# A change to a kernel

A Trainium2 kernel in raw Bass. Each change is traced through the code before it is run; then its result is given, and at the end why.

## The inputs

From the reference program:

~~~python
D_MODEL = 1024
BATCH = 1
SEQ = 512
DEPTH = 2
N_MIXERS = 2
N_HGRN_LAYERS = (DEPTH + 1) // 2
N_DSA_LAYERS = DEPTH // 2
HGRN_EXPAND = 128
HGRN_HEADS = D_MODEL // HGRN_EXPAND
HGRN_DK = HGRN_EXPAND
HGRN_DV = D_MODEL // HGRN_HEADS
HGRN_CHUNK = 32
ATT_HEADS = 16
ATT_HEAD_DIM = D_MODEL // ATT_HEADS
ATT_KV_HEADS = 2
ATT_GROUP = ATT_HEADS // ATT_KV_HEADS
IDX_HEADS = 8
IDX_HEAD_DIM = 64
TOPK_MAX = 256
Q_BLOCK = 128
DSA_SPLITS = (ATT_HEADS * ATT_HEAD_DIM, ATT_KV_HEADS * ATT_HEAD_DIM, ATT_KV_HEADS * ATT_HEAD_DIM,
              IDX_HEADS * IDX_HEAD_DIM, IDX_HEAD_DIM, IDX_HEADS)
DSA_IN_WIDTH = sum(DSA_SPLITS)
REL_BUCKETS = 32
REL_MAX_DIST = 128
D_FF = 2816
CONV_WIDTH = 3
EPS = 1e-6
NEG_BIG = -1e30
TINY = 1e-30
N_MIXERS_2 = 3
GRID_W = 64
N_HEADS = 16
HEAD_DIM = D_MODEL // N_HEADS
N_KV_HEADS = 4
ROPE_THETA = 10000.0
HY_ORDER = 2
HY_EMB_DIM = 33
HY_FILTER_WIDTH = 64
HY_FAST_DECAY = 0.3
HY_SLOW_DECAY = 1.5
HY_TARGET = 1e-2
S5_GROUP = 16
def setup_inputs(seed=0):
    out = dict(first_inputs(seed))
    for name, value in second_inputs(seed + 1).items():
        if name != "x":
            out[name + "_2"] = value
    return out
def setup_inputs(seed=0):
    import zlib
    import numpy as np
    out = dict(_drawn_inputs(seed))
    spreads = {}
    factors = {'rel_bias': 4.501,
     'ffn_conv_b': 3.834,
     'norm1_g_2': 4.652,
     'norm2_g_2': 6.547,
     'final_g_2': 2.957,
     'attn_q_gain_2': 8.0,
     'attn_k_gain_2': 8.0,
     'hy_conv_b_2': 4.749,
     'hy_f_b1_2': 4.105,
     'hy_f_b2_2': 3.017,
     'hy_f_freq_2': 8.0,
     'ffn_conv_b_2': 8.0}
    for name, (base, spread) in spreads.items():
        noise = np.random.default_rng([zlib.crc32(name.encode()), seed]).standard_normal(out[name].shape)
        drawn = base * np.exp(spread * noise) if base else spread * noise
        out[name] = __import__('jax').numpy.asarray(drawn.astype(out[name].dtype))
    for name, factor in factors.items():
        out[name] = (out[name] * factor).astype(out[name].dtype)
    return out
~~~

## The kernel

This version passes the check below. Parts that the changes do not touch are left out, as marked.

~~~python
import math
from contextlib import ExitStack
import numpy as np
import concourse.bass as bass
from concourse import mybir
F = mybir.dt.float32
R = mybir.dt.float32r
ALU = mybir.AluOpType
ACTF = mybir.ActivationFunctionType
AX_X = mybir.AxisListType.X
MUL, ADD, SUB = ALU.mult, ALU.add, ALU.subtract
L = 512
D = 1024
NT = D // 128
# ... lines 15 to 17 left out
EPS = 1e-6
# ... lines 19 to 24 left out
GROUPS = ((0, 4), (4, 8), (8, 11))
ACT_RING = 10
NE, NADA = 4, 7
STAT, OTHER, OB, HB = 7, 3, 3, 7
# ... lines 29 to 46 left out
ADA = {0: (0, 0, 6), 1: (0, 6, 6), 2: (1, 0, 12)}
# ... lines 48 to 55 left out
    at = 0
# ... lines 57 to 66 left out
def shape_constants():
# ... lines 68 to 89 left out
    c["sin"] = np.sin(ang).astype(f32)[:, pair].T
    perm = np.zeros((128, 128), f32)
    i = np.arange(0, 128, 2)
# ... lines 93 to 100 stand in the diff
    fr = np.linspace(1e-4, 15, 16, dtype=f32)
    a2 = (w[:, None] * fr[None, :]).astype(f32)
    z = np.concatenate([tl[:, None], np.cos(a2), -np.sin(a2)], axis=1).astype(f32)
# ... lines 104 to 117 left out
    def then_inc(self, sem, by):
        return self
# ... lines 120 to 124 left out
    def wait_ge(self, sem, value):
        if self.e is not None and self.seen.get(sem, 0) < value:
            self.seen[sem] = value
            self.e.wait_ge(sem, value)
    @property
    def matmul(self):
        return self.e.matmul if self.e else nothing
# ... lines 132 to 135 left out
    def activation(self):
        return self.e.activation if self.e else nothing
# ... lines 138 to 144 left out
    def tensor_tensor(self):
        return self.e.tensor_tensor if self.e else nothing
# ... lines 147 to 150 left out
    def scalar_tensor_tensor(self):
        return self.e.scalar_tensor_tensor if self.e else nothing
# ... lines 153 to 159 left out
    def reciprocal(self):
        return self.e.reciprocal if self.e else nothing
# ... lines 162 to 171 left out
    def memset(self):
        return self.e.memset if self.e else nothing
# ... lines 174 to 180 left out
    def mark(self, name, *events, by=1):
        self.total[name] = self.total.get(name, 0) + by
        for event in events:
            self.value[event] = (name, self.total[name])
        self.newest[name.split("_")[0]] = (name, self.total[name])
        return (self.handles[name] if self.handles else None), by
    def end(self, engine, stage):
        self.value["end", stage, engine] = self.newest[engine]
    def at(self, *event):
        if self.counted is None:
            return None, 0
        name, value = self.counted[event]
        return self.handles[name], value
# ... lines 194 to 199 left out
        placed, at = [], 0
# ... lines 201 to 203 left out
        items.append(dict(key=key, parts=placed, kt=parts[0].shape[1], n=at, i=len(items)))
# ... lines 205 to 264 left out
def build(nc, A, out):
    ctx = ExitStack()
    with ctx:
        names = [0]
        def sb(shape, dt=F, stack=ctx):
            names[0] += 1
            return stack.enter_context(nc.sbuf_tensor(f"sb{names[0]}", list(shape), dt))
        ps = [ctx.enter_context(nc.psum_tensor(f"ps{b}", [128, 512], F)) for b in range(8)]
# ... lines 273 to 278 left out
        ident, ones = sb([128, 128]), sb([128, 128])
        quad = sb([128, 4, L])
        sq, ht = ([quad[:, 2 * i + n, :] for n in range(2)] for i in range(2))
        rb = [sb([128, L]) for _ in range(2)]
        eps, warm = sb([128, 1]), sb([128, 1])
# ... lines 284 to 287 left out
        g1c = sb([128, 8])
# ... lines 289 to 326 left out
        with ExitStack() as st:
            T = Memory()
            T.q = sb([128, 8, L], stack=st)
# ... lines 330 to 336 stand in the diff
            T.PT = [sb([128, 4, L], stack=st), quad]
            T.mx, T.nm, T.sm, T.rs = (sb([128, 8], stack=st) for _ in range(4))
# ... lines 339 to 350 left out
        def v(name, i=0, n=1):
            a, m = VEC[name]
            assert i + n <= m
            return vec[:, a + i:a + i + n]
# ... lines 355 to 373 left out
        def conv_weights(n):
            if n in (0, 1):
                wt = lambda tap, tile: v("cw0", 132 * n + 44 * tap + tile)
                bias = lambda tile: v("cb0", 44 * n + tile)
# ... lines 378 to 394 left out
        mark, at = signals.mark, signals.at
        def pe_program(pe):
            mark, at, end = signals.mark, signals.at, signals.end
            freed = [None] * 8
# ... lines 399 to 414 left out
            def project(sem, key, banks, done, then, tile=None, ready=None, rows=None, cols=(0, 1)):
# ... lines 416 to 423 left out
                for k in rows:
                    for event in ready(k):
                        pe.wait_ge(*at(*event))
                    for j in cols:
                        bk = banks[j]
                        c = slice(128 * j, 128 * j + 128)
                        last = k == it["kt"] - 1
                        m = product(ps[bk][:, :], [((a[:, k, c], b[:, k, c]), tile(k))], k == 0, last)
                        if last:
                            m.then_inc(*mark(sem, done[j], *([("used", key)] if j == 1 else [])))
                            freed[bk] = then[j]
            def project_tokens(key, c0, n, o, tt, ready):
                a, b = w_views(items[key])
                wait_weights(key)
                c = slice(128 * tt, 128 * tt + 128)
                for k in range(NT):
                    for event in ready(k):
# ... lines 441 to 449 stand in the diff
                    for i in ((0, 1) if gain else (0,)):
# ... lines 451 to 457 stand in the diff
                    then = [[("x", r, 2 * n + i)] for i in range(2)]
                    if stats and n == 3:
                        project(sem, keys[n], banks[n % 2], names, then, tile=tile, ready=ready, cols=(0,))
                        squared(4)
                        squared(5)
                        project(sem, keys[n], banks[n % 2], names, then, tile=tile, ready=ready, cols=(1,))
                    else:
                        project(sem, keys[n], banks[n % 2], names, then, tile=tile, ready=ready)
# ... lines 466 to 471 left out
            def begin():
                pe.wait_ge(*at("onehot"))
                pe.wait_ge(*at("rel_bias"))
                for i in range(2):
                    pe.matmul(ps[5 + i][0:16, 0:320], relb[:, :], oh[:, 320 * i:320 * i + 320], start=True, stop=True).then_inc(
                        *mark("pe_begin", ("bias_mm", i)))
                    freed[5 + i] = [("bias", i)]
                pe.wait_ge(*at("ones"))
                pe.wait_ge(*at("ident"))
# ... lines 481 to 487 stand in the diff
                    b = j % 4
# ... lines 489 to 494 left out
            def hgrn():
# ... lines 496 to 515 left out
                def head(h, rows):
# ... lines 517 to 540 left out
                def values(h):
# ... lines 542 to 558 left out
                    m.then_inc(*mark("pe_hgrn", ("o_mm", h)))
                    freed[OB] = [("o", h)]
# ... lines 561 to 567 stand in the diff
                for h in range(8):
                    for i, n in enumerate(ORDER):
                        if h < 7 and i < NT:
                            head(h + 1, (i,))
                        scores(h, n, LEVEL_BANKS[n_level % 4])
# ... lines 573 to 580 stand in the diff
            def ffn(n):
                stage, sem = f"ffn{n}", "pe_ffn"
                ready = lambda k: [("h", stage, k, "hi"), ("h", stage, k, "lo")]
                done, turns = [0], [0]
                r0 = {0: 2, 1: 6, 2: 11, 3: 15}[n]
                def ada_finish(upto):
                    for b in range(done[0], upto):
                        wait_bank(6)
                        pe.wait_ge(*at("ada", n, 8 * b + 7))
                        for i in range(4):
                            c = 4 * b + i
                            m = pe.matmul(ps[6][:, c:c + 1], acc[b % 2][:, 128 * i:128 * i + 128], ones[:, 0:1], start=True, stop=True,
                                          skip_group_check=True)
# ... lines 594 to 600 left out
                def down(gi):
                    q0, q1 = GROUPS[gi]
                    t0 = 2 * q0
                    last = gi == len(GROUPS) - 1
                    residual(sem, r0 + gi, [(stage, "down", gi, j) for j in range(4)], ((0, 1), (4, 5)),
                             lambda k: [("a", n, t0 + k, "hi"), ("a", n, t0 + k, "lo")],
                             tile=lambda k: (N.ah[:, (t0 + k) % ACT_RING, :], N.al[:, (t0 + k) % ACT_RING, :]),
                             stats=last, gain=n == 1)
# ... lines 609 to 624 left out
            def attend(stage, logits, value, M):
                units = UNITS[stage]
                n, sem = len(units), f"pe_{stage}"
                def turn(u):
                    keys = units[u][2]
                    for e in range(2):
                        b = TBANK[e]
                        pe.wait_ge(*at("scaled", stage, u, e))
                        wait_bank(b)
                        for s in range(keys // 128):
                            c = slice(128 * s, 128 * s + 128)
                            m = pe.transpose(ps[b][:, c], M.P[2 * (u % 4) + e][:, c], ident[:, :])
                        m.then_inc(*mark(sem, ("turned", stage, u, e)))
                        freed[b] = [("pt", stage, u, e)]
# ... lines 639 to 664 left out
            def dsa():
# ... lines 666 to 725 left out
                residual("pe_dsa", 5, [("dsa", "out", j) for j in range(4)], ((2, 3), (4, 5)),
# ... lines 727 to 753 stand in the diff
                    turn([2 * g, 2 * g + 1])
                for tt in range(4):
                    b = tt % 2
                    wait_bank(b)
                    project_tokens(("attn", "v"), 0, 256, ps[b][:, 0:256], tt, ready).then_inc(
                        *mark("pe_attn", ("av_mm", tt), *([("used", ("attn", "v"))] if tt == 3 else [])))
                    freed[b] = [("av", tt)]
                for c in range(4):
# ... lines 762 to 767 stand in the diff
                    pe.wait_ge(*at("rot", 4 + j))
                    pe.wait_ge(*at("rot", 3))
# ... lines 770 to 781 left out
            def hyena():
# ... lines 783 to 845 left out
                def invert(i):
                    wait_weights(("hy", "iv"))
                    for ft in range(2):
                        pe.wait_ge(*at("y", i, ft, "hi"))
                        pe.wait_ge(*at("y", i, ft, "lo"))
                        for ct in range(2):
# ... lines 852 to 854 left out
                            for half, (qc, qs) in enumerate(((0, 3), (2, 1))):
                                pairs = [((Y.yh[:, ft, q, cs], Y.yl[:, ft, q, cs]),
                                          (ivh[:, ft, 256 * g:256 * g + 256], ivl[:, ft, 256 * g:256 * g + 256]))
                                         for q, g in ((qc, half), (qs, 2 + half))]
                                m = product(ps[b][:, 256 * half:256 * half + 256], pairs, ft == 0 and half == 0, ft == 1,
                                            skip_group_check=True)
# ... lines 861 to 892 left out
                residual("pe_hy", 14, [("hy", "out", j) for j in range(4)], ((2, 3), (4, 5)),
# ... lines 894 to 899 stand in the diff
                        wait_bank(b)
                        for i in range(4):
                            j = 4 * half + i
                            pe.wait_ge(*at("x", 18, j))
                            m = pe.transpose(ps[b][:, 128 * i:128 * i + 128], x[:, j, 128 * tt:128 * tt + 128], ident[:, :])
                        m.then_inc(*mark("pe_end", ("out_turned", tt, half)))
# ... lines 906 to 926 stand in the diff
            mark, at, end = signals.mark, signals.at, signals.end
            def fence(stage):
                for eng in ("pe", "act", "dve", "pool"):
                    act.wait_ge(*at("end", stage, eng))
            def split(number):
# ... lines 932 to 939 left out
                    act.wait_ge(*at("used", by_number[it["before"]]["key"]))
# ... lines 941 to 951 stand in the diff
                    if shift is None:
                        act.wait_ge(*at("t", stage, j))
                        m = act.activation(hh[:, j, :], t[:, :], ACTF.Copy)
                    else:
                        act.wait_ge(*at("t", stage, j))
                        m = act.activation(hh[:, j, :], t[:, :], ACTF.Identity, bias=mod[:, shift + j:shift + j + 1])
# ... lines 958 to 969 stand in the diff
                    dst = (ht if i else sq)[j % 2]
                    if j >= 2:
                        act.wait_ge(*at("sq_used", r, i, j - 2))
                    act.activation(dst[:, :], x[:, j, :], ACTF.Square, scale=g).then_inc(*mark("act_sq", ("sq", r, i, j)))
# ... lines 974 to 980 left out
            def begin():
                act.dma_start(oh[:, :], A["c_onehot"]).then_inc(*mark("ld_onehot", ("onehot",), by=16))
                act.dma_start(relb[:, :], A["rel_bias"]).then_inc(*mark("ld_relb", ("rel_bias",), by=16))
                act.dma_start(vec[:, :], A["vec"]).then_inc(*mark("ld_vec", ("vec",), by=16))
# ... lines 985 to 991 stand in the diff
                        act.wait_ge(*at("sq0_used", j - 2))
                    act.activation(sq[j % 2][:, :], x[:, j, :], ACTF.Square).then_inc(*mark("act_begin", ("sq0", j)))
                    if j == 3:
                        split(0)
            def hgrn():
                fence("begin")
                act.wait_ge(*at("lb", 0))
                act.activation(lbt[:, 1, :], lbt[:, 0, :], ACTF.Exp).then_inc(*mark("act_hgrn", ("lb", 1)))
# ... lines 1000 to 1011 left out
                def head_inputs(h):
# ... lines 1013 to 1019 left out
                    act.activation(H.K[i][:, :], ps[0][:, :], ACTF.Sigmoid, scale=-1.0).then_inc(*mark("act_hgrn", ("k_raw", h)))
                    act.wait_ge(*at("q_mm", h))
                    act.copy(H.Q[i][:, :], ps[1][:, :]).then_inc(*mark("act_hgrn", ("q", h)))
                    act.wait_ge(*at("lb", 5))
# ... lines 1024 to 1030 stand in the diff
                        act.wait_ge(*at("far_used", h - 1))
                    dst, src = (H.SO[:, 0:512], slice(0, 512)) if n == 8 else (H.SO[:, 512:768], slice(0, 256))
# ... lines 1033 to 1035 left out
                for h in range(8):
# ... lines 1037 to 1045 left out
                    if h >= 2:
                        act.wait_ge(*at("o2_sum", h - 2))
                    act.activation(sq[i][:, :], ps[OB][:, :], ACTF.Square).then_inc(*mark("act_hgrn", ("o2", h)))
                    if h >= 2:
                        act.wait_ge(*at("m_o", h - 2))
                    else:
                        act.wait_ge(*at("h", "hgrn", 6 + h, "lo"))
                    act.activation(ht[i][:, :], ps[OB][:, :], ACTF.Copy, scale=v("gate_norm")).then_inc(*mark("act_hgrn", ("o", h)))
# ... lines 1054 to 1059 stand in the diff
                residual(1, [("hgrn", "out", j) for j in range(4)])
                end("act", "hgrn")
            def ada_load(n, slot):
                if n not in ADA:
                    return
                layer, b0, blocks = ADA[n]
                steps = 8 * blocks // ADA_SLOTS
                first = 0 if slot == 0 else min(steps * (slot - 1) + NADA, 8 * blocks)
# ... lines 1068 to 1073 left out
            def ffn(n, before):
# ... lines 1075 to 1080 left out
                def conv(cv, tile, b, dst, name):
                    wt, bias = cv
# ... lines 1083 to 1140 left out
            def dsa(before):
# ... lines 1142 to 1179 left out
                for c in range(4):
                    for i in range(2):
                        j, b = 2 * c + i, ((0, 1) if c % 2 else (2, 3))[i]
                        act.wait_ge(*at("dq_mm", j))
                        act.activation(S.q[:, j, :], ps[b][:, :], ACTF.Copy, scale=0.125).then_inc(*mark("act_dsa", ("dq", j)))
                    ahead(("dsa", "q", c))
                def soften(u, e):
# ... lines 1187 to 1191 left out
                    act.activation(P, P, ACTF.Exp, bias=S.nm[:, c:c + 1], scale=1.0, accum_out=S.sm[:, c:c + 1]).then_inc(
                        *mark("act_dsa", ("exp", "dsa", u, e)))
                attend("dsa", S, soften)
# ... lines 1195 to 1210 stand in the diff
                waiting = []
                def rotate(n, b, gain):
# ... lines 1213 to 1216 left out
                    act.activation(T.qg[i][:, :], ps[b][:, :], ACTF.Copy, scale=gain).then_inc(*mark("act_attn", ("rot_g", n)))
                    if n >= 2:
                        act.wait_ge(*at("rot_sum", n - 2))
# ... lines 1220 to 1226 stand in the diff
                for g in range(2):
                    turn([2 * g, 2 * g + 1], (0, 1) if g else (2, 3), v("k_gain"))
                    ahead(("attn", "kk", g))
                for tt in range(4):
                    act.wait_ge(*at("av_mm", tt))
                    act.copy(T.V[:, tt, :], ps[tt % 2][:, 0:256]).then_inc(*mark("act_attn", ("av", tt)))
# ... lines 1233 to 1245 left out
            def hyena(before):
# ... lines 1247 to 1334 left out
                    act.activation(hh[:, j, :], Y.u[:, j, :], ACTF.Copy).then_inc(*mark("act_h", ("h", "hy_o", j, "hi")))
# ... lines 1336 to 1366 stand in the diff
            mark, at, end = signals.mark, signals.at, signals.end
            def fence(stage):
                for eng in ("pe", "act", "dve", "pool"):
                    dve.wait_ge(*at("end", stage, eng))
            def step(*name):
                return mark("dve_step", name)
            def split_low(number):
                if number >= len(by_number):
                    return
                it = by_number[number]
                n, w = it["kt"] * it["n"], it["w"]
                dve.wait_ge(*at("hi", it["key"]))
                dve.tensor_tensor(wl[w][:, 0:n], raw[it["r"]][:, 0:n], wh[w][:, 0:n].bitcast(F), SUB).then_inc(*mark("dve_lo", ("lo", it["key"])))
            def ahead(key):
                after = items[key]["i"] + NW
                if after < len(by_number) and not by_number[after]["special"]:
                    split_low(after)
# ... lines 1384 to 1391 stand in the diff
                    if j >= 2:
                        dve.wait_ge(*at("h", stage, j - 2, "hi"))
                        dve.wait_ge(*at("h", stage, j - 2, "lo"))
                    dve.scalar_tensor_tensor(t[:, :], x[:, j, :], gain(j), ps[STAT][:, :], MUL, MUL).then_inc(*mark("dve_h", ("t", stage, j)))
                    dve.wait_ge(*at("h", stage, j, "hi"))
                    high = hh[:, j, :].bitcast(F)
                    if shift is None:
                        m = dve.tensor_tensor(hl[:, j, :], t[:, :], high, SUB)
                    else:
                        m = dve.scalar_tensor_tensor(hl[:, j, :], t[:, :], mod[:, shift + j:shift + j + 1], high, ADD, SUB)
                    m.then_inc(*mark("dve_h", ("h", stage, j, "lo")))
                    if j == 1 and within:
# ... lines 1404 to 1417 stand in the diff
                        j, b = 2 * n + i, banks[n % 2][i]
# ... lines 1419 to 1424 left out
                        m.then_inc(*mark("dve_x", ("x", r, j)))
# ... lines 1426 to 1434 left out
                    dve.tensor_copy(x[:, j, :], ps[j % 4][:, :]).then_inc(*mark("dve_x", ("x", 0, j)))
                split_low(0)
            def hgrn():
# ... lines 1438 to 1492 left out
                def head_output(h):
                    i = h % 2
                    dve.wait_ge(*at("o", h))
# ... lines 1496 to 1503 stand in the diff
                    dve.tensor_scalar(H.P[i][:, :], H.P[i][:, :], lbt[:, 3, h:h + 1], lbt[:, 2, h:h + 1], MUL, ADD).then_inc(
# ... lines 1505 to 1507 left out
                    for k, n in enumerate(ORDER):
                        if n is not None:
# ... lines 1510 to 1521 stand in the diff
                residual(1, ((2, 3), (4, 5)), [("hgrn", "out", j) for j in range(4)])
                end("dve", "hgrn")
            def ffn(n, before):
# ... lines 1525 to 1527 left out
                scale = None if n < 2 else scale_of(stage)
                fence(before)
                def conv(cv, tile, b, dst, name):
                    dve.wait_ge(*at(name + "_0", n, tile))
                    found = taps(dst, ps[b], offset)
                    for k, (tap, o, i) in enumerate(found):
                        last = k == len(found) - 1
# ... lines 1535 to 1673 left out
            def end_and_modulated():
                dve.wait_ge(*at("mod", 0))
                dve.tensor_scalar(g1c[:, :], mod[:, 8:16], 1.0, None, ADD).then_inc(*step("g1", "attn", 0))
                dve.wait_ge(*at("g1", "attn", 0))
# ... lines 1678 to 1703 stand in the diff
                    dve.tensor_tensor(T.t2[i][:, :], ps[b2][:, :], T.sin[:, :], MUL).then_inc(*mark("dve_attn", ("rot_sin", n)))
                    dve.tensor_tensor(T.qg[i][:, :], T.qg[i][:, :], T.cos[:, :], MUL).then_inc(*mark("dve_attn", ("rot_cos", n)))
                    dve.wait_ge(*at("rot_cos", n))
                    dve.tensor_tensor(T.t2[i][:, :], T.t2[i][:, :], T.qg[i][:, :], ADD).then_inc(*mark("dve_attn", ("rot_t", n)))
                def rotate_end(n):
                    i = n % 2
# ... lines 1710 to 1716 stand in the diff
                        rotate_end(n)
                    for n in waiting["middle"]:
                        rotate_middle(n)
                    waiting["end"], waiting["middle"] = waiting["middle"], new
# ... lines 1721 to 1738 left out
            def hyena(before):
# ... lines 1740 to 1825 left out
                    dve.tensor_tensor(dst[:, 2, :], e[:, 0:256], ps[bB][:, 0:256], SUB).then_inc(*step(name, "cos", i, ft))
# ... lines 1827 to 1901 left out
                dve.tensor_tensor(hl[:, 6, :], Y.u[:, 6, :], hh[:, 6, :].bitcast(F), SUB).then_inc(*mark("dve_h", ("h", "hy_o", 6, "lo")))
# ... lines 1903 to 1909 stand in the diff
                fence("ffn3")
                for tt in range(4):
                    dve.wait_ge(*at("out_turned", tt, 1))
# ... lines 1913 to 1933 stand in the diff
            mark, at, end = signals.mark, signals.at, signals.end
            def fence(stage):
                for eng in ("pe", "act", "dve", "pool"):
                    pool.wait_ge(*at("end", stage, eng))
            def low(dst, src, high, sem, name):
                pool.wait_ge(*at(*name, "hi"))
# ... lines 1940 to 1946 stand in the diff
                def ones_for(h):
# ... lines 1948 to 1956 left out
            def scale(stage, M):
# ... lines 1958 to 2017 left out
        def sp_program(sp):
# ... lines 2019 to 2049 left out
            sp.wait_ge(*at("bias", 0))
            sp.wait_ge(*at("bias", 1))
# ... lines 2052 to 2057 left out
            load("cmin", S.cmin[:, :], A["c_cmin"])
            load("cadd", S.cadd[:, :], A["c_cadd"])
# ... lines 2060 to 2066 stand in the diff
            fence("ffn2")
            load("w1", Y.w1[:, :], A["hy_f_w1_2"][0])
# ... lines 2069 to 2152 left out
~~~

## The check

Each version is built for the chip and then run in the instruction-level simulator with its race detector on. The run must end, and the outputs must be finite and agree with the reference within bounds. A version can fail by a data race, a semaphore race, a deadlock, NaN or inf, wrong values, a read of memory that it has not written, or a refusal by the build. The simulator fills memory that was never written with NaN and refuses most reads of bytes that still belong to an earlier tile.

## Change 1, to the kernel above

~~~diff
--- before.py
+++ after.py
@@ -93,8 +93,6 @@
     perm[i + 1, i] = -1.0
     perm[i, i + 1] = 1.0
     c["perm"] = perm
-    g = np.arange(128) // 64
-    c["pairs"] = (g[:, None] == g[None, :]).astype(f32)
     order = np.concatenate([np.arange(0, L, 2), np.arange(1, L, 2)])
     tl = np.linspace(0.0, 1.0, L, dtype=f32)
     w = (f32(2.0 * math.pi) * np.arange(L, dtype=f32) / f32(L)).astype(f32)
@@ -330,7 +328,7 @@
             T.kr = sb([128, 4, L], stack=st)
             T.V = sb([128, 4, 256], stack=st)
             T.cos, T.sin = sb([128, L], stack=st), sb([128, L], stack=st)
-            T.perm, T.pairs = sb([128, 128], stack=st), sb([128, 128], stack=st)
+            T.perm = sb([128, 128], stack=st)
             T.qg = [sb([128, L], stack=st) for _ in range(2)]
             T.t2 = [sb([128, L], stack=st) for _ in range(2)]
             T.P = [sb([128, L], stack=st) for _ in range(4)] + T.qg + T.t2
@@ -441,9 +439,21 @@
                         pe.wait_ge(*at(*event))
                     m = product(o, [((hh[:, k, c], hl[:, k, c]), (a[:, k, c0:c0 + n], b[:, k, c0:c0 + n]))], k == 0, k == NT - 1)
                 return m
-            def sums(bank, squares, over, first, last):
-                return pe.matmul(ps[bank][:, :], over[:, :], squares[:, :], start=first, stop=last)
-            def normalise(stage):
+            def sums(bank, squares, first, last):
+                for tt in range(4):
+                    m = pe.matmul(ps[bank][32 * tt:32 * tt + 32, 0:128], ones[:, 0:32], squares[:, 128 * tt:128 * tt + 128],
+                                  start=first, stop=last, skip_group_check=True)
+                return m
+            def spread(bank, i, name):
+                pe.wait_ge(*at("inverse", *name))
+                for tt in range(4):
+                    p = slice(32 * tt, 32 * tt + 32)
+                    if tt:
+                        pe.wait_ge(*at("spread", *name, tt - 1))
+                    pe.matmul(ps[bank][:, 128 * tt:128 * tt + 128], ones[p, :], rb[i][p, 0:128], start=True, stop=True,
+                              skip_group_check=True).then_inc(*mark("pe_stat", ("spread", *name, tt), *([("spread", *name)] if tt == 3 else [])))
+            def normalise(stage, i):
+                spread(STAT, i, (stage,))
                 freed[STAT] = [("t", stage, 7)]
             def residual(sem, r, keys, banks, ready, tile=None, stats=True, gain=False):
                 def squared(j):
@@ -451,7 +461,7 @@
                         if j == 0:
                             wait_bank((STAT, OTHER)[i])
                         pe.wait_ge(*at("sq", r, i, j))
-                        sums((STAT, OTHER)[i], (ht if i else sq)[j % 2], ones, j == 0, j == NT - 1).then_inc(
+                        sums((STAT, OTHER)[i], (ht if i else sq)[j % 2], j == 0, j == NT - 1).then_inc(
                             *mark("pe_stat", ("sq_used", r, i, j), *([("stat", r, i)] if j == NT - 1 else [])))
                 for n in range(4):
                     names = [("res", r, 2 * n + i) for i in range(2)]
@@ -481,7 +491,7 @@
                 for j in range(NT + 2):
                     if j >= 2:
                         pe.wait_ge(*at("sq0", j - 2))
-                        sums(STAT, sq[j % 2], ones, j == 2, j == NT + 1).then_inc(
+                        sums(STAT, sq[j % 2], j == 2, j == NT + 1).then_inc(
                             *mark("pe_begin", ("sq0_used", j - 2), *([("stat", 0, 0)] if j == NT + 1 else [])))
                     if j >= NT:
                         continue
@@ -561,7 +571,9 @@
                 def head_sums(h):
                     wait_bank(HB)
                     pe.wait_ge(*at("o2", h))
-                    sums(HB, sq[h % 2], ones, True, True).then_inc(*mark("pe_hgrn", ("o2_sum", h)))
+                    sums(HB, sq[h % 2], True, True).then_inc(*mark("pe_hgrn", ("o2_sum", h)))
+                def head_spread(h):
+                    spread(HB, (h + 1) % 2, ("head", h))
                     freed[HB] = [("m", h)]
                 head(0, None)
                 n_level = 0
@@ -573,8 +585,11 @@
                         n_level += 1
                         if i == 3 and h:
                             head_sums(h - 1)
+                        if i == 6 and h:
+                            head_spread(h - 1)
                     values(h)
                 head_sums(7)
+                head_spread(7)
                 residual("pe_hgrn", 1, [("hgrn", "out", j) for j in range(4)], ((2, 3), (4, 5)),
                          lambda k: [("h", "mix", k, "hi"), ("h", "mix", k, "lo")])
                 end("pe", "hgrn")
@@ -727,27 +742,47 @@
                          lambda k: [("h", "dsa_o", k, "hi"), ("h", "dsa_o", k, "lo")])
                 end("pe", "dsa")
             def end_and_modulated():
+                spread(STAT, 1, ("attn",))
                 freed[STAT] = [("t", "attn", 7)]
-                freed[OTHER] = [("mean", "attn")]
+                spread(OTHER, 0, ("final",))
+                freed[OTHER] = [("x", 9, 7)]
             def attention():
                 ready = lambda k: [("h", "attn", k, "hi"), ("h", "attn", k, "lo")]
-                waiting = []
+                waiting = dict(middle=[], end=[])
                 def rotate_middle(n):
                     b1, b2 = ((4, 5), (6, 7))[n % 2]
                     wait_bank(b1)
-                    for name in ("cos", "sin", "perm", "pairs"):
+                    for name in ("cos", "sin", "perm"):
                         pe.wait_ge(*at(name))
                     pe.wait_ge(*at("rot_sq", n))
-                    sums(b1, sq[n % 2], T.pairs, True, True).then_inc(*mark("pe_attn", ("rot_sum", n)))
-                    freed[b1] = [("rot", n)]
+                    for e in range(2):
+                        for half in range(2):
+                            p = 64 * e + 32 * half
+                            m = pe.matmul(ps[b1][p:p + 32, 0:256], ones[64 * e:64 * e + 64, 0:32], sq[n % 2][64 * e:64 * e + 64, 256 * half:256 * half + 256],
+                                          start=True, stop=True, skip_group_check=True)
+                    m.then_inc(*mark("pe_attn", ("rot_sum", n)))
                     pe.wait_ge(*at("rot_g", n))
                     wait_bank(b2)
                     pe.matmul(ps[b2][:, :], T.perm[:, :], T.qg[n % 2][:, :], start=True, stop=True).then_inc(*mark("pe_attn", ("rot_perm", n)))
                     freed[b2] = [("rot_sin", n)]
+                def rotate_end(n):
+                    b1 = ((4, 5), (6, 7))[n % 2][0]
+                    pe.wait_ge(*at("inverse", "rot", n))
+                    for half in range(2):
+                        if half:
+                            pe.wait_ge(*at("spread", "rot", n, 0))
+                        for e in range(2):
+                            p = slice(64 * e + 32 * half, 64 * e + 32 * half + 32)
+                            m = pe.matmul(ps[b1][64 * e:64 * e + 64, 256 * half:256 * half + 256], ones[p, 0:64], rb[n % 2][p, 0:256],
+                                          start=True, stop=True, skip_group_check=True)
+                        m.then_inc(*mark("pe_stat", ("spread", "rot", n, half), *([("spread", "rot", n)] if half else [])))
+                    freed[b1] = [("rot", n)]
                 def turn(new):
-                    for n in waiting:
+                    for n in waiting["end"]:
+                        rotate_end(n)
+                    for n in waiting["middle"]:
                         rotate_middle(n)
-                    waiting[:] = new
+                    waiting["end"], waiting["middle"] = waiting["middle"], new
                 for g in range(2):
                     project("pe_attn", ("attn", "kk", g), (0, 1) if g else (2, 3), [("rot_mm", 2 * g + i) for i in range(2)],
                             [[("rot_sq", 2 * g + i)] for i in range(2)], ready=ready)
@@ -762,6 +797,7 @@
                     project("pe_attn", ("attn", "q", c), (0, 1) if c % 2 else (2, 3), [("rot_mm", 4 + 2 * c + i) for i in range(2)],
                             [[("rot_sq", 4 + 2 * c + i)] for i in range(2)], ready=ready)
                     turn([4 + 2 * c, 5 + 2 * c])
+                turn([])
                 turn([])
                 def logits(u):
                     j, tt, keys = UNITS["attn"][u]
@@ -894,6 +930,7 @@
                          lambda k: [("h", "hy_o", k, "hi"), ("h", "hy_o", k, "lo")])
                 end("pe", "hy")
             def finish():
+                spread(STAT, 1, ("final2",))
                 for tt in range(4):
                     for half in range(2):
                         b = (2 * tt + half) % 4
@@ -906,21 +943,21 @@
                         freed[b] = [("out", tt, half)]
             begin()
             end("pe", "begin")
-            normalise("hgrn")
+            normalise("hgrn", 0)
             hgrn()
-            normalise("ffn0")
+            normalise("ffn0", 1)
             ffn(0)
-            normalise("dsa")
+            normalise("dsa", 0)
             dsa()
-            normalise("ffn1")
+            normalise("ffn1", 1)
             ffn(1)
             end_and_modulated()
             attention()
-            normalise("ffn2")
+            normalise("ffn2", 0)
             ffn(2)
-            normalise("hy")
+            normalise("hy", 1)
             hyena()
-            normalise("ffn3")
+            normalise("ffn3", 0)
             ffn(3)
             finish()
         def act_program(act):
@@ -941,11 +978,10 @@
                 act.activation(wh[w][:, 0:n], raw[it["r"]][:, 0:n], ACTF.Copy).then_inc(*mark("act_hi", ("hi", it["key"])))
             def ahead(key):
                 split(items[key]["i"] + NW)
-            def factor(bank, n, done, name):
+            def rms(i, bank, n, done, name, width=128):
                 act.wait_ge(*at(*done))
-                act.activation(ps[bank][:, :], ps[bank][:, :], ACTF.Ln, bias=eps[:, 0:1], scale=1.0 / n).then_inc(*mark("act_stat", ("log", *name)))
-                act.wait_ge(*at("log", *name))
-                act.activation(ps[bank][:, :], ps[bank][:, :], ACTF.Exp, scale=-0.5).then_inc(*mark("act_stat", ("factor", *name)))
+                act.activation(rb[i][:, 0:width], ps[bank][:, 0:width], ACTF.Sqrt, bias=eps[:, 0:1], scale=1024.0 / n).then_inc(
+                    *mark("act_stat", ("rms", *name)))
             def shifted(stage, shift, then=None):
                 for j in range(NT):
                     t = ht[j % 2]
@@ -958,12 +994,12 @@
                     m.then_inc(*mark("act_h", ("h", stage, j, "hi")))
                     if j == 3 and then:
                         ahead(then)
-            def normalise(stage, r, then, shift=None):
-                factor(STAT, D, ("stat", r, 0), (stage,))
+            def normalise(stage, i, r, then, shift=None):
+                rms(i, STAT, D, ("stat", r, 0), (stage,))
                 shifted(stage, shift, then)
             def squares(r, j, gain):
                 if j == 4:
-                    act.activation(warm[:, :], eps[:, :], ACTF.Ln).then_inc(*mark("act_stat"))
+                    act.activation(warm[:, :], eps[:, :], ACTF.Sqrt).then_inc(*mark("act_stat"))
                 for i in ((0, 1) if gain else (0,)):
                     g = v("final_norm", j) if i else 1.0
                     act.wait_ge(*at("x", r, j))
@@ -985,7 +1021,7 @@
                 act.wait_ge(*at("eps"))
                 act.wait_ge(*at("vec"))
                 act.activation(cact[:, :], v("c", 0, 8), ACTF.Silu).then_inc(*mark("act_stat", ("cact",)))
-                act.activation(warm[:, :], eps[:, :], ACTF.Ln).then_inc(*mark("act_stat"))
+                act.activation(warm[:, :], eps[:, :], ACTF.Sqrt).then_inc(*mark("act_stat"))
                 for j in range(NT):
                     act.wait_ge(*at("x", 0, j))
                     if j >= 2:
@@ -1024,7 +1060,7 @@
                     act.wait_ge(*at("k_raw", h))
                     act.activation(H.K[i][:, :], H.K[i][:, :], ACTF.Copy, scale=lbt[:, 3, h:h + 1]).then_inc(*mark("act_hgrn", ("k", h)))
                 def head_rms(h):
-                    factor(HB, 128, ("o2_sum", h), ("head", h))
+                    rms((h + 1) % 2, HB, 128, ("o2_sum", h), ("head", h))
                 def collect(h, n):
                     act.wait_ge(*at("scores", h, n))
                     if h:
@@ -1054,6 +1090,7 @@
                     if h < 7:
                         ahead(("hgrn", "fq", h + 1))
                 head_rms(7)
+                act.wait_ge(*at("spread", "head", 7))
                 for j in range(NT):
                     act.wait_ge(*at("m", j))
                     act.activation(hh[:, j, :], H.M[:, j, :], ACTF.Copy).then_inc(*mark("act_h", ("h", "mix", j, "hi")))
@@ -1195,16 +1232,10 @@
                 residual(5, [("dsa", "out", j) for j in range(4)])
                 end("act", "dsa")
             def end_and_modulated():
-                one, two = rb[0][:, :], rb[1][:, :]
-                act.wait_ge(*at("stat", 8, 0))
-                act.activation(one, ps[STAT][:, :], ACTF.Ln, bias=eps[:, 0:1], scale=1.0 / D).then_inc(*mark("act_stat", ("log", "final")))
-                act.wait_ge(*at("log", "final"))
-                act.activation(two, one, ACTF.Exp, scale=-1.0).then_inc(*mark("act_stat", ("square", "final")))
+                rms(0, STAT, D, ("stat", 8, 0), ("final",))
                 act.wait_ge(*at("mean", "attn"))
-                act.activation(ps[STAT][:, :], two, ACTF.Ln, bias=eps[:, 0:1], scale=1.0 / D).then_inc(*mark("act_stat", ("log", "attn")))
-                act.wait_ge(*at("logs", "attn"))
-                act.activation(ps[STAT][:, :], ps[STAT][:, :], ACTF.Exp, scale=-0.5).then_inc(*mark("act_stat", ("factor", "attn")))
-                act.activation(two, one, ACTF.Exp, scale=-0.5).then_inc(*mark("act_stat", ("factor", "final")))
+                act.activation(rb[1][:, 0:128], rb[1][:, 0:128], ACTF.Sqrt, bias=eps[:, 0:1], scale=1024.0 * 1024.0 / D).then_inc(
+                    *mark("act_stat", ("rms", "attn")))
                 shifted("attn", 0, ("ffn1", "down", len(GROUPS) - 1, 3))
             def attention(before):
                 fence(before)
@@ -1220,7 +1251,7 @@
                     act.activation(sq[i][:, :], ps[b][:, :], ACTF.Square).then_inc(*mark("act_attn", ("rot_sq", n)))
                 def turn(new, banks, gain):
                     for n in waiting:
-                        factor(((4, 5), (6, 7))[n % 2][0], 64, ("rot_sum", n), ("rot", n))
+                        rms(n % 2, ((4, 5), (6, 7))[n % 2][0], 64, ("rot_sum", n), ("rot", n), 256)
                     waiting[:] = new
                     for i, n in enumerate(new):
                         rotate(n, banks[i], gain)
@@ -1336,31 +1367,31 @@
                 residual(14, [("hy", "out", j) for j in range(4)])
                 end("act", "hy")
             def finish():
-                factor(STAT, D, ("stat", 17, 0), ("final2",))
+                rms(1, STAT, D, ("stat", 17, 0), ("final2",))
                 fence("ffn3")
                 for tt in range(4):
                     act.wait_ge(*at("out_turned", tt, 0))
                     act.copy(ot[:, tt, 0:512], ps[(2 * tt) % 4][:, :]).then_inc(*mark("act_end", ("out", tt, 0)))
             begin()
             end("act", "begin")
-            factor(STAT, D, ("stat", 0, 0), ("hgrn",))
+            rms(0, STAT, D, ("stat", 0, 0), ("hgrn",))
             split(1)
             shifted("hgrn", None)
             split(2)
             hgrn()
-            normalise("ffn0", 1, ("hgrn", "out", 3))
+            normalise("ffn0", 1, 1, ("hgrn", "out", 3))
             ffn(0, "hgrn")
-            normalise("dsa", 4, ("ffn0", "down", len(GROUPS) - 1, 3))
+            normalise("dsa", 0, 4, ("ffn0", "down", len(GROUPS) - 1, 3))
             dsa("ffn0")
-            normalise("ffn1", 5, ("dsa", "out", 3))
+            normalise("ffn1", 1, 5, ("dsa", "out", 3))
             ffn(1, "dsa")
             end_and_modulated()
             attention("ffn1")
-            normalise("ffn2", 10, ("attn", "out", 3), 24)
+            normalise("ffn2", 0, 10, ("attn", "out", 3), 24)
             ffn(2, "attn")
-            normalise("hy", 13, ("ffn2", "down", len(GROUPS) - 1, 3), 48)
+            normalise("hy", 1, 13, ("ffn2", "down", len(GROUPS) - 1, 3), 48)
             hyena("ffn2")
-            normalise("ffn3", 14, ("hy", "out", 3), 72)
+            normalise("ffn3", 0, 14, ("hy", "out", 3), 72)
             ffn(3, "hy")
             finish()
         def dve_program(dve):
@@ -1384,8 +1415,11 @@
             def low(dst, src, high, sem, name):
                 dve.wait_ge(*at(*name, "hi"))
                 dve.tensor_tensor(dst, src, high.bitcast(F), SUB).then_inc(*mark(sem, (*name, "lo")))
+            def inverse(i, name, width=128):
+                dve.wait_ge(*at("rms", *name))
+                dve.reciprocal(rb[i][:, 0:width], rb[i][:, 0:width]).then_inc(*mark("dve_stat", ("inverse", *name)))
             def shifted(stage, r, gain, shift, then=None, within=None):
-                dve.wait_ge(*at("factor", stage))
+                dve.wait_ge(*at("spread", stage))
                 for j in range(NT):
                     t = ht[j % 2]
                     dve.wait_ge(*at("x", r, j))
@@ -1404,14 +1438,17 @@
                         within()
                     if j == 3 and then:
                         ahead(then)
-            def modulated(stage, r, layer, gain, first, then):
+            def normalise(stage, i, r, gain, shift=None, then=None, within=None):
+                inverse(i, (stage,))
+                shifted(stage, r, gain, shift, then, within)
+            def modulated(stage, i, r, layer, gain, first, then):
                 base = 48 * layer + 8 * first
                 dve.wait_ge(*at("mod", 2 if layer else 1))
                 dve.tensor_scalar(g1c[:, :], mod[:, base + 8:base + 16], 1.0, None, ADD).then_inc(*step("g1", stage, 0))
                 dve.wait_ge(*at("g1", stage, 0))
                 dve.tensor_tensor(g1c[:, :], g1c[:, :], v(gain, 8 * layer, 8), MUL).then_inc(*step("g1", stage, 1))
                 dve.wait_ge(*at("g1", stage, 1))
-                shifted(stage, r, lambda j: g1c[:, j:j + 1], base, then)
+                normalise(stage, i, r, lambda j: g1c[:, j:j + 1], base, then)
             def residual(r, banks, keys, scale=None, stats=True):
                 for n in range(4):
                     for i in range(2):
@@ -1496,8 +1533,10 @@
                     dve.wait_ge(*at("g", h))
                     dve.tensor_tensor(H.M[:, h, :], H.M[:, h, :], ht[i][:, :], MUL).then_inc(*mark("dve_hgrn", ("m_o", h)))
                     dve.wait_ge(*at("m_o", h))
-                    dve.wait_ge(*at("factor", "head", h))
+                    dve.wait_ge(*at("spread", "head", h))
                     dve.tensor_tensor(H.M[:, h, :], H.M[:, h, :], ps[HB][:, :], MUL).then_inc(*mark("dve_hgrn", ("m", h)))
+                def head_inverse(h):
+                    inverse((h + 1) % 2, ("head", h))
                 for h in range(8):
                     i = h % 2
                     dve.wait_ge(*at("f", h))
@@ -1510,12 +1549,15 @@
                             level(h, n)
                         if k >= LAG:
                             collect(h, ORDER[k - LAG])
+                        if k == 3 and h:
+                            head_inverse(h - 1)
                         if k == 4:
                             ahead(("hgrn", "fq", h))
                         if k == 6 and h:
                             head_output(h - 1)
                     for n in ORDER[-LAG:]:
                         collect(h, n)
+                head_inverse(7)
                 head_output(7)
                 for j in range(NT):
                     low(hl[:, j, :], H.M[:, j, :], hh[:, j, :], "dve_h", ("h", "mix", j))
@@ -1678,26 +1720,32 @@
                 dve.tensor_tensor(g1c[:, :], g1c[:, :], v("norm1", 0, 8), MUL).then_inc(*step("g1", "attn", 1))
                 dve.wait_ge(*at("g1", "attn", 1))
                 dve.tensor_tensor(g1c[:, :], g1c[:, :], v("final_norm", 0, 8), MUL).then_inc(*step("g1", "attn", 2))
-                two = rb[1][:, :]
+                one, two = (rb[i][:, 0:128] for i in range(2))
+                inverse(0, ("final",))
+                dve.wait_ge(*at("inverse", "final"))
                 dve.wait_ge(*at("stat", 8, 1))
-                dve.wait_ge(*at("square", "final"))
-                dve.tensor_tensor(two, two, ps[OTHER][:, :], MUL).then_inc(*mark("dve_stat", ("mean", "attn")))
-                dve.wait_ge(*at("log", "attn"))
-                dve.tensor_tensor(ps[STAT][:, :], rb[0][:, :], ps[STAT][:, :], ADD).then_inc(*mark("dve_stat", ("logs", "attn")))
+                dve.tensor_tensor(two, one, ps[OTHER][:, 0:128], MUL).then_inc(*step("mean", "half"))
+                dve.wait_ge(*at("mean", "half"))
+                dve.tensor_tensor(two, two, one, MUL).then_inc(*mark("dve_stat", ("mean", "attn")))
+                dve.wait_ge(*at("rms", "attn"))
+                dve.reciprocal(two, two).then_inc(*step("second"))
+                dve.wait_ge(*at("second"))
+                dve.scalar_tensor_tensor(two, two, 32.0, one, MUL, MUL).then_inc(*mark("dve_stat", ("inverse", "attn")))
                 dve.wait_ge(*at("g1", "attn", 2))
                 shifted("attn", 8, lambda j: g1c[:, j:j + 1], 0, ("ffn1", "down", len(GROUPS) - 1, 3))
-                dve.wait_ge(*at("factor", "final"))
+                dve.wait_ge(*at("spread", "final"))
                 for j in range(NT):
-                    dve.scalar_tensor_tensor(x[:, j, :], x[:, j, :], v("final_norm", j), rb[1][:, :], MUL, MUL).then_inc(*mark("dve_x", ("x", 9, j)))
+                    dve.scalar_tensor_tensor(x[:, j, :], x[:, j, :], v("final_norm", j), ps[OTHER][:, :], MUL, MUL).then_inc(*mark("dve_x", ("x", 9, j)))
             def attention(before):
                 fence(before)
                 waiting = dict(middle=[], end=[])
                 def rotate_middle(n):
                     i = n % 2
                     b2 = ((4, 5), (6, 7))[i][1]
+                    inverse(i, ("rot", n), 256)
                     dve.wait_ge(*at("rot_perm", n))
                     if n == 0:
-                        for name in ("cos", "sin", "perm", "pairs"):
+                        for name in ("cos", "sin", "perm"):
                             dve.wait_ge(*at(name))
                     if n >= 2:
                         dve.wait_ge(*at("rot", n - 2))
@@ -1710,7 +1758,7 @@
                     b1 = ((4, 5), (6, 7))[i][0]
                     dst = T.kr[:, n, :] if n < 4 else T.q[:, n - 4, :]
                     dve.wait_ge(*at("rot_t", n))
-                    dve.wait_ge(*at("factor", "rot", n))
+                    dve.wait_ge(*at("spread", "rot", n))
                     dve.tensor_tensor(dst, T.t2[i][:, :], ps[b1][:, :], MUL).then_inc(*mark("dve_attn", ("rot", n)))
                 def turn(new):
                     for n in waiting["end"]:
@@ -1903,7 +1951,8 @@
                 residual(14, ((2, 3), (4, 5)), [("hy", "out", j) for j in range(4)], scale_of("hy"))
                 end("dve", "hy")
             def finish():
-                dve.wait_ge(*at("factor", "final2"))
+                inverse(1, ("final2",))
+                dve.wait_ge(*at("spread", "final2"))
                 for j in range(NT):
                     dve.wait_ge(*at("x", 17, j))
                     dve.scalar_tensor_tensor(x[:, j, :], x[:, j, :], v("final2", j), ps[STAT][:, :], MUL, MUL).then_inc(*mark("dve_x", ("x", 18, j)))
@@ -1913,21 +1962,21 @@
                     dve.tensor_copy(ot[:, tt, 512:1024], ps[(2 * tt + 1) % 4][:, :]).then_inc(*mark("dve_end", ("out", tt, 1)))
             begin()
             end("dve", "begin")
-            shifted("hgrn", 0, lambda j: v("attn_norm", j), None, within=lambda: split_low(1))
+            normalise("hgrn", 0, 0, lambda j: v("attn_norm", j), within=lambda: split_low(1))
             hgrn()
-            shifted("ffn0", 1, lambda j: v("ffn_norm", j), None, ("hgrn", "out", 3))
+            normalise("ffn0", 1, 1, lambda j: v("ffn_norm", j), None, ("hgrn", "out", 3))
             ffn(0, "hgrn")
-            shifted("dsa", 4, lambda j: v("attn_norm", 8 + j), None, ("ffn0", "down", len(GROUPS) - 1, 3))
+            normalise("dsa", 0, 4, lambda j: v("attn_norm", 8 + j), None, ("ffn0", "down", len(GROUPS) - 1, 3))
             dsa("ffn0")
-            shifted("ffn1", 5, lambda j: v("ffn_norm", 8 + j), None, ("dsa", "out", 3))
+            normalise("ffn1", 1, 5, lambda j: v("ffn_norm", 8 + j), None, ("dsa", "out", 3))
             ffn(1, "dsa")
             end_and_modulated()
             attention("ffn1")
-            modulated("ffn2", 10, 0, "norm2", 3, ("attn", "out", 3))
+            modulated("ffn2", 0, 10, 0, "norm2", 3, ("attn", "out", 3))
             ffn(2, "attn")
-            modulated("hy", 13, 1, "norm1", 0, ("ffn2", "down", len(GROUPS) - 1, 3))
+            modulated("hy", 1, 13, 1, "norm1", 0, ("ffn2", "down", len(GROUPS) - 1, 3))
             hyena("ffn2")
-            modulated("ffn3", 14, 1, "norm2", 3, ("hy", "out", 3))
+            modulated("ffn3", 0, 14, 1, "norm2", 3, ("hy", "out", 3))
             ffn(3, "hy")
             finish()
         def pool_program(pool):
@@ -1940,7 +1989,7 @@
                 pool.tensor_tensor(dst, src, high.bitcast(F), SUB).then_inc(*mark(sem, (*name, "lo")))
             def begin():
                 pool.memset(ones[:, :], 1.0).then_inc(*mark("pool_begin", ("ones",)))
-                pool.memset(eps[:, :], EPS).then_inc(*mark("pool_begin", ("eps",)))
+                pool.memset(eps[:, :], 1024 * EPS).then_inc(*mark("pool_begin", ("eps",)))
             def hgrn():
                 fence("begin")
                 pool.wait_ge(*at("scratch"))
@@ -2060,7 +2109,7 @@
             w1 = items["attn", "kk", 0]["i"]
             weights(w0 + 6, w1 + 6)
             fence("ffn1")
-            for name, t in (("cos", T.cos), ("sin", T.sin), ("perm", T.perm), ("pairs", T.pairs)):
+            for name, t in (("cos", T.cos), ("sin", T.sin), ("perm", T.perm)):
                 load(name, t[:, :], A[f"c_{name}"])
             w2 = items["hy", "in", 0]["i"]
             weights(w1 + 6, w2 + 6)
~~~

### Trace

1. Inventory, in diff order.
- Constants: `c["pairs"]`, the tile `T.pairs` and its load go.
- `sums`: four M=32 matmuls into `ps[bank][32*tt:32*tt+32, 0:128]`.
- `spread`: new, K=32 matmuls from `rb[i][p, 0:128]` into 128-column blocks, semaphore `pe_stat`.
- PE `normalise` and `residual`: `normalise` takes an index; `freed[STAT]` comes after the spread.
- hgrn: `head_spread(h-1)` at i == 6, on HB = 7.
- `end_and_modulated`: spreads on STAT = 7 and OTHER = 3; `freed[OTHER]` becomes `("x", 9, 7)`.
- Rotation: `rotate_end`, two-deep `waiting`, one more `turn([])`, banks 4 to 7.
- ACT: `factor` (Ln, Exp) becomes `rms` (Sqrt) into `rb[i]`; a wait on `("spread","head",7)`; new combined-norm arithmetic.
- DVE: `inverse` (reciprocal in `rb`), waits renamed from `factor` to `spread`, `head_inverse` at k == 3.
- Pool: `eps` is 1024*EPS. SP: three rotation loads.

2. Arithmetic of a plain norm. For tt = 0, `ones[:, 0:32]` against columns 0:128 puts the sum S of token 0..127 on partitions 0..31. For tt = 3, tokens 384..511 go to partitions 96..127. `rms` gives sqrt(1024/n*S + 1024*EPS) = 32*sqrt(S/n+EPS). The reciprocal is 1/(32r). `spread` sums 32 equal rows, so 1/r reaches all 128 partitions. Columns 128*tt match the token block. Values agree.

3. Bits of PSUM. In `sums` every tt has `start=first`, and each writes its own quadrant. By the Trainium skill's PSUM page, the clear covers the bank only on the quadrants written, so tt = 1 does not clear the bits of tt = 0, and j = 1..7 accumulate onto bits set at j = 0. In `spread` each `start=True` clears the other blocks' bits but not their data, and nothing accumulates there. Sound.

4. Do row tiles collide in a bank? In `spread`, tt = 1 uses rows 32..63 and the same four quadrants as tt = 0. The line `pe.wait_ge(*at("spread", *name, tt - 1))` separates them. `rotate_middle` has K=64 row tiles at 0 and 64 with no wait, with outputs at p = 0, 32, 64, 96, four different quadrants. `rotate_end`, half 0: rows 0..31 write partitions 0..63, rows 64..95 write 64..127; half 1 waits for half 0. The skill's measured collision is per bank and quadrant, though its quoted vendor text speaks of the whole bank between row tiles, while allowing different column tiles in one bank. These pairs differ in column tile as well, which answers the quoted text. The start partitions used here (0/32/64/96 for the 32-wide tiles, 0 and 64 for the 64-wide ones) are legal tile positions.

5. Rotation values. Partitions 64e+32half hold sums over the 64 rows of head e for tokens 256half..+255. The scale 1024/64 gives 32r again. `ones[p, 0:64]` returns it to rows 64e..64e+63, columns 256half. The width passed is 256 in both `rms` and `inverse`. Correct.

6. Combined norm. `one` = 1/(32r1). `two` = one*S2*one = S2/(1024 r1²). Sqrt with scale 1024*1024/D gives 32*r2; the reciprocal, times 32.0, times `one`, gives 1/(32 r1 r2), spread to 1/(r1 r2). `x` times final norm times `ps[OTHER]` uses 1/r1. DVE waits stand between each dependent pair: `("inverse","final")`, `("mean","half")`, `("rms","attn")`, `("second",)`. Each name has a mark: `step("mean","half")`, `step("second")`.

7. OTHER overwritten while DVE still reads it? The PE first waits `("inverse","attn")` for STAT, which DVE marks after its read of `ps[OTHER][:, 0:128]`. Only then does the OTHER spread start. Later use of bank 3 has `freed[OTHER] = [("x", 9, 7)]`, marked by the last reader. STAT's overwrite likewise follows ACT's `rms` through `inverse`.

8. Reuse of `rb`. Indices by stage: hgrn 0, heads (h+1)%2, ffn0 1, dsa 0, ffn1 1, final 0 with attn 1, rot n%2, ffn2 0, hy 1, ffn3 0, final2 1; all three programs agree. Head 1 rewrites `rb[0]` after `("o2_sum", 1)`, a PE matmul issued after the hgrn spread; matmuls complete in program order. Head h+2 waits o2_sum h+2, issued after spread h (i == 6 of trip h+1 against i == 3 of trip h+3). ffn0 rewrites `rb[1]`, last read by head 6, behind the wait on spread of head 7. rot n waits rot_sum n, which the PE issues after `rotate_end(n-2)`. Ordered throughout. Uses of `rb` in omitted lines cannot be seen.

9. Turns on the PE. `turn([0,1])` does nothing; `turn([2,3])` runs middle 0, 1; `turn([4,5])` runs end 0, 1 then middle 2, 3; the final two `turn([])` run end 8, 9 with middle 10, 11, then end 10, 11. End n needs DVE's inverse n from the previous turn, which needs ACT's rms n, which needs rot_sum n of that previous turn. Middle n+2 waits for bank b1, `("rot", n)`, which DVE produces in its end n after the spread. No cycle. The DVE's closing calls are omitted, but it already had two stages.

10. Hgrn cycle? In trip h, PE i == 3 issues head_sums(h-1) after the fourth scores. DVE at k == 3 has issued level 3 before `head_inverse(h-1)`, so the PE can reach the sum. At i == 6 the PE wants that inverse; at k == 6 DVE has issued level 6 and `collect(h, ORDER[k - LAG])` before waiting for the spread. The fourth-last score bank (i = 2) must be collected by then, which depends on LAG, not printed. ACT's place for `head_rms(h-1)` is also omitted: if it followed `head_inputs(h+1)`, whose projection ends at i == 7, the PE wait at i == 6 would close a cycle. No printed line shows this; the question remains open as risk.

11. Bank 7 between i == 3 and i == 6 has no `freed` entry. The printed other users are head banks 0, 1 and OB = 3; the LEVEL_BANKS definition is omitted, and in hgrn bank 7 is named only as HB and STAT. After head 7, `freed[HB]` is `("m", 7)` and residual's `wait_bank(STAT)` honours it.

12. Leftovers. `eps` readers printed are `rms` and the Sqrt warm-ups only, whose values are unused. `pairs` is gone from the constant, allocation, load and both wait lists. PSUM reads by ACT and DVE are legal; each DVE op has one PSUM tensor input. All 128 partitions of `rb[:, 0:width]` are written before reading, width 256 included, so no NaN arises.

13. Weighing. No fault follows from printed lines. The riskiest new access is the PE rewriting the statistics bank in `spread`; `pe.wait_ge(*at("inverse", *name))` closes it, since inverse follows ACT's read. The residual danger is a wait cycle in hgrn through unprinted ACT order. The forecast is that the check passes.

Verdict before the run: it passes the check (chance of passing: 75 in 100).

### Result

The version passed the check.

## Why change 1 passed

A near version failed with a data race:

~~~text
PsumBankConflict: PSUM bank conflict (core 0): PE WRITE(ps7) and the earlier PE WRITE(ps7) both use PSUM bank 7, partitions 0-31, and nothing orders them: the earlier instruction is PE instruction #67 and engine PE is only synchronized with PE instructions through #66. PSUM collision: two Tensor Engine matmuls from different row tiles (stationary operands at SBUF partitions 0 and 32, tiling mode 32x128) write the same PSUM bank quadrant (partitions 0-127 and 0-127) without ordering. The PE array runs different row tiles of one tiling mode concurrently; on trn2 this is NRT error 1004 (PSUM_COLLISION) at 4 or more fp32 columns per matmul and silently wrong sums at 1-2 columns.
[cut]
~~~

From that version to this one:

~~~diff
--- before.py
+++ after.py
@@ -449,7 +449,8 @@
                 for tt in range(4):
                     p = slice(32 * tt, 32 * tt + 32)
-                    m = pe.matmul(ps[bank][:, 128 * tt:128 * tt + 128], ones[p, :], rb[i][p, 0:128], start=True, stop=True,
-                                  skip_group_check=True)
-                m.then_inc(*mark("pe_stat", ("spread", *name)))
+                    if tt:
+                        pe.wait_ge(*at("spread", *name, tt - 1))
+                    pe.matmul(ps[bank][:, 128 * tt:128 * tt + 128], ones[p, :], rb[i][p, 0:128], start=True, stop=True,
+                              skip_group_check=True).then_inc(*mark("pe_stat", ("spread", *name, tt), *([("spread", *name)] if tt == 3 else [])))
             def normalise(stage, i):
                 spread(STAT, i, (stage,))
@@ -768,10 +769,12 @@
                     b1 = ((4, 5), (6, 7))[n % 2][0]
                     pe.wait_ge(*at("inverse", "rot", n))
-                    for e in range(2):
-                        for half in range(2):
+                    for half in range(2):
+                        if half:
+                            pe.wait_ge(*at("spread", "rot", n, 0))
+                        for e in range(2):
                             p = slice(64 * e + 32 * half, 64 * e + 32 * half + 32)
                             m = pe.matmul(ps[b1][64 * e:64 * e + 64, 256 * half:256 * half + 256], ones[p, 0:64], rb[n % 2][p, 0:256],
                                           start=True, stop=True, skip_group_check=True)
-                    m.then_inc(*mark("pe_stat", ("spread", "rot", n)))
+                        m.then_inc(*mark("pe_stat", ("spread", "rot", n, half), *([("spread", "rot", n)] if half else [])))
                     freed[b1] = [("rot", n)]
                 def turn(new):
~~~

The easiest place to break is `spread`. Its four matmuls take `ones[p, :]` and `rb[i][p, 0:128]` from rows 0, 32, 64 and 96, yet each writes all four quadrants of one bank. Disjoint columns do not help. The message and the Trainium skill's PSUM page state the rule: two TensorE writes from different row tiles of one tiling mode into one bank and quadrant collide unless ordered.

The order comes from `pe.wait_ge(*at("spread", *name, tt - 1))`, which meets the increment now attached to each matmul.

The near version incremented once, after the loop. Its message names ps7, partitions 0 and 32, mode 32x128, output partitions 0-127. That shape is `ones[p, :]` at tt = 0 and 1. Bank 7 serves both STAT and HB, and the call is not named; the hgrn normalise is likely.

`rotate_end` had the same fault on the near version's text (not run that far). With e outermost, e = 0 at half 0 and half 1 used rows 0 and 32 and wrote partitions 0-63. Now the halves are outermost, with `pe.wait_ge(*at("spread", "rot", n, 0))` between them, and the two matmuls inside a half write 0-63 and 64-127. The forward `sums` uses all 128 rows, so it has no row tiles.

The trace in hindsight. The forecast was right. Step 4 decided it: it found the shared quadrants and quoted the wait.

Step 12 is false in "`eps` readers printed are `rms` and the Sqrt warm-ups only": the combined norm's own Sqrt on `rb[1][:, 0:128]` also has `bias=eps[:, 0:1]`. Its scale of 1024.0 * 1024.0 / D suits 1024 * EPS, as step 6 computed.

Step 4's "which answers the quoted text" is a guess. The vendor sentence bars different row tiles from one bank without a column exception; the measurement covers one bank and quadrant. The simulator accepts those pairs; the chip stays not run.

Steps 8, 10 and 11 touch left-out lines. The pass settles step 10's possible hgrn wait cycle, and the bank doubt for the checker.

To carry over. When a matmul is split into K=32 or K=64 row tiles that share a PSUM bank, list each one's start row and output quadrants; where two different row tiles of one tiling mode share a quadrant, look for an increment on the earlier matmul, or on a matmul between the two, and a PE wait before the later one on it, directly or through a chain of other engines' waits (as `("inverse", ...)` gives between two spreads here), or for an explicit PE drain between them, disjoint columns notwithstanding.
